# A change to a kernel

A Trainium2 kernel in raw Bass. Each change is traced through the code before it is run; then its result is given, and at the end why.

## The inputs

From the reference program:

~~~python
D_MODEL = 1024
BATCH = 1
SEQ = 1024
DEPTH = 1
DEC_BATCH = 8
DEC_SEQ = 16
PAST_LEN = 1024
CHUNK = 64
Q_BLOCK = 2 * CHUNK
N_HEADS = 16
HEAD_DIM = D_MODEL // N_HEADS
ATT_W = N_HEADS * HEAD_DIM
D_RNN = D_MODEL
RNN_BLOCKS = 16
RNN_BW = D_RNN // RNN_BLOCKS
CONV_W = 4
RG_C = 8.0
D_FF = ((8 * D_MODEL // 3 + 255) // 256) * 256
N_BRANCH = 2
N_MOD = 9
MACARON_W = 0.5
EPS = 1e-6
FGT_BIAS_INIT = 3.0
IN_COLS = 2 * D_RNN + 3 * ATT_W + N_HEADS + N_BRANCH * D_MODEL
IN_SPLITS = (D_RNN, 2 * D_RNN, 2 * D_RNN + ATT_W, 2 * D_RNN + 2 * ATT_W, 2 * D_RNN + 3 * ATT_W, 2 * D_RNN + 3 * ATT_W + N_HEADS, 2 * D_RNN + 3 * ATT_W + N_HEADS + D_MODEL)
kernel_name = 'hybrid_rglru_fox_macaron_stream_step'
~~~

The reference program's inputs, by name, type and shape:

~~~text
x_prompt: float32 [1, 1024, 1024]
x_sample: float32 [8, 16, 1024]
cache_k: float32 [1, 8, 1024, 16, 64]
cache_v: float32 [1, 8, 1024, 16, 64]
cache_logf: float32 [1, 8, 1024, 16]
state_conv: float32 [1, 8, 3, 1024]
state_rglru: float32 [1, 8, 1024]
c_prompt: float32 [1, 1024]
c_sample: float32 [8, 1024]
w_ada: float32 [1, 1024, 9216]
b_ada: float32 [1, 9216]
ffn1_norm: float32 [1, 1024]
ffn1_w1: float32 [1, 1024, 2816]
ffn1_w3: float32 [1, 1024, 2816]
ffn1_w2: float32 [1, 2816, 1024]
mix_norm: float32 [1, 1024]
w_in: float32 [1, 1024, 7184]
b_fgt: float32 [1, 16]
conv_w: float32 [1, 4, 1024]
conv_b: float32 [1, 1024]
rg_wa: float32 [1, 16, 64, 64]
rg_ba: float32 [1, 1024]
rg_wx: float32 [1, 16, 64, 64]
rg_bx: float32 [1, 1024]
rg_lam: float32 [1, 1024]
w_br_rnn: float32 [1, 1024, 1024]
w_br_att: float32 [1, 1024, 1024]
w_out: float32 [1, 1024, 1024]
ffn2_norm: float32 [1, 1024]
ffn2_w1: float32 [1, 1024, 2816]
ffn2_w3: float32 [1, 1024, 2816]
ffn2_w2: float32 [1, 2816, 1024]
final_norm: float32 [1024]
w_ada_f: float32 [1024, 2048]
b_ada_f: float32 [2048]
~~~

## The kernel

This version passes the check below. Parts that the changes do not touch are left out, as marked.

~~~python
import numpy as np
from contextlib import ExitStack
import concourse.bass as bass
from concourse import mybir
F32 = mybir.dt.float32
F32R = mybir.dt.float32r
ALU = mybir.AluOpType
ACT = mybir.ActivationFunctionType
D = 1024
TP, SB, ST = 1024, 8, 16
TS = SB * ST
T = TP + TS
PAST = 1024
H, HD = 16, 64
KT = D // 128
CH = 384
# ... lines 17 to 33 left out
def program(nc, ctx, a, o):
    def sb(stack, name, shape, dt=F32):
        return stack.enter_context(nc.sbuf_tensor(name, shape, dt))
    S = {}
# ... lines 38 to 54 left out
    def sem(name):
        name, _ = LATER.get(name, (name, 0))
        if name not in S:
            S[name] = ctx.enter_context(nc.semaphore(name))
        return S[name]
    psum = ctx.enter_context(nc.psum_tensor("psum", [128, 8 * 512], F32))
    ps = [psum[:, 512 * n:512 * n + 512] for n in range(8)]
# ... lines 62 to 183 left out
    NEWK = PAST // 128
# ... lines 185 to 223 left out
    ou = [sb(patf, f"ou{n}", [128, TP]) for n in range(2)]
# ... lines 225 to 229 left out
    before = 16 * TP + 2 * 8 * HD + 3 * 16 + 128
# ... lines 231 to 282 left out
    def mm3(eng, out, whi, wlo, ahi, alo, first, last, opens=None):
# ... lines 284 to 286 left out
        eng.matmul(out, whi, alo, start=False, stop=False)
        return eng.matmul(out, wlo, ahi, start=False, stop=last)
# ... lines 289 to 376 left out
    def setup_scalar(eng):
        eng.sem_inc(sem("proj_free"), 6)
        eng.sem_inc(sem("tok_moved"), 2)
        eng.sem_inc(sem("ri_moved"), 2)
        for n in range(2):
            eng.sem_inc(sem(f"tok_stored{n}"), 16)
            eng.sem_inc(sem(f"st_stored{n}"), 16)
            eng.sem_inc(sem(f"a_stored{n}"), 16)
# ... lines 385 to 414 left out
    def setup_gpsimd(eng):
        eng.sem_inc(sem("w_lo_done"), CREDIT)
# ... lines 417 to 420 left out
        eng.affine_select(out=ident[:], in_=ident[:], compare_op=ALU.not_equal, fill=1.0, base=0,
                          pattern=[[-1, 128]], channel_multiplier=1).then_inc(sem("const"), 1)
# ... lines 423 to 425 left out
        eng.affine_select(out=mask_f[:], in_=mask_f[:], compare_op=ALU.is_ge, fill=MASKED, base=0,
                          pattern=[[-1, 128]], channel_multiplier=1).then_inc(sem("const"), 1)
# ... lines 428 to 433 left out
        eng.affine_select(out=mask_f[0:ST, :].rearrange("p (h q) -> p h q", q=ST),
                          in_=mask_f[0:ST, :].rearrange("p (h q) -> p h q", q=ST), compare_op=ALU.not_equal,
                          fill=1.0, base=0, pattern=[[0, 8], [-1, ST]], channel_multiplier=1).then_inc(sem("const"), 1)
# ... lines 437 to 449 left out
    def setup_tensor(eng):
        eng.sem_inc(sem("w_used"), CREDIT - 1)
        eng.sem_inc(sem("x_turned"), CREDIT)
        eng.sem_inc(sem("pa_s"), 16)
# ... lines 454 to 522 left out
    def setup_vector(eng):
        eng.sem_inc(sem("x_moved"), CREDIT)
        eng.sem_inc(sem("y_free"), CREDIT)
# ... lines 526 to 602 left out
        eng.activation(stats(n, c), stats(n, c), ACT.Sqrt, scale=1.0 / D, bias=eps_col[:]).then_inc(sem("rms_ready"), 1)
# ... lines 604 to 662 left out
        bank = ps[STAT_BANKS[n][c]][:, CH // parts * part:CH // parts * (part + 1)]
        last = eng.reciprocal(bank, bank)
# ... lines 665 to 748 left out
    def wait_product(eng, f, p, w, j, s, first=False):
# ... lines 750 to 755 left out
    def wait_taken(eng, f, p, w, j, s, first=False):
# ... lines 757 to 767 left out
    def wait_step(eng, f, p, w, name, s, first=False):
# ... lines 769 to 790 left out
    def left_sum(eng, f, p, w, j, first=False):
# ... lines 792 to 800 left out
    def left_hi(eng, f, p, w, j, first=False):
# ... lines 802 to 849 left out
    def up_tensor(eng, f):
        def plain(n):
# ... lines 852 to 861 left out
            for which, bank in ((0, 2 * (n % 2)), (1, 2 * (n % 2) + 1)):
# ... lines 863 to 865 left out
                for k in range(KT):
                    opens = sem("w_used") if (n, which, k) == (0, 0, 0) else None
                    done = mm3(eng, ps[bank][:, 0:CH], whi[k], wlo[k], acts_hi[:, k, tokens_of(c)],
                               acts_lo[:, k, tokens_of(c)], k == 0, k == KT - 1, opens)
                if (n, which) == (5, 0):
                    done.then_inc(sem("w_used"), 1)
                if f == 1 and (n, which) == (0, 0):
                    norm_sum(eng, 2, 2)
            done.then_inc(sem("a_full"), 1)
        def product(p, w, j, s, first=False):
# ... lines 876 to 941 left out
        def keep(p, w, j, s, first=False):
# ... lines 943 to 946 left out
        def gate(p, j, s, first=False):
# ... lines 948 to 985 left out
        keep(0, 0, M1, 0, first=True)
        left_hi(eng, f, 0, 0, A22, first=True)
        keep(0, 0, M5, 0, first=True)
        gate(0, M2, 0, first=True)
        right_split_hi(eng, f, 1, T1)
        right_split_hi(eng, f, 1, T3)
        gate(0, M7, 0, first=True)
        right_split_hi(eng, f, 1, T2)
        right_split_hi(eng, f, 1, T4)
        gate(0, M3, 0, first=True)
        gate(0, M4, 0, first=True)
        keep(0, 0, M1, 1, first=True)
        left_hi(eng, f, 0, 1, A11)
        gate(0, M2, 1, first=True)
        left_hi(eng, f, 0, 1, A12)
        keep(0, 0, M5, 1, first=True)
        left_hi(eng, f, 0, 1, S1)
        left_hi(eng, f, 0, 1, S2)
        gate(0, M7, 1, first=True)
        left_hi(eng, f, 0, 1, S3)
        gate(0, M3, 1, first=True)
        left_hi(eng, f, 0, 1, S4)
        gate(0, M4, 1, first=True)
# ... lines 1009 to 1039 left out
        def out(p, w, j, s, other, first=False):
# ... lines 1041 to 1051 left out
        def c11(p, w, s, first=False):
# ... lines 1053 to 1055 left out
        def sum_u(p, w, s, first=False):
            wait_product(eng, f, p, w, M6, s, first)
            eng.tensor_tensor(m1[s][:], product_in(M6, s, first), m1[s][:], ALU.add).then_inc(sem("up_moved"), 1)
        def sum_v(p, w, s, first=False):
# ... lines 1060 to 1062 left out
        def sum_w(p, w, s, first=False):
            wait_product(eng, f, p, w, M7, s, first)
            eng.tensor_tensor(m1[s][:], product_in(M7, s, first), m1[s][:], ALU.add).then_inc(sem("up_step"), 1)
        def c22(p, w, s, first=False):
            wait_step(eng, f, p, w, "V", s, first)
            out(p, w, M7, s, m5[s][:], first)
        def c12(p, w, s, first=False):
            wait_product(eng, f, p, w, M3, s, first)
            out(p, w, M3, s, m5[s][:], first)
        def c21(p, w, s, first=False):
# ... lines 1073 to 1128 left out
        left_sum(eng, f, 0, 0, S1, first=True)
        left_sum(eng, f, 0, 0, S2, first=True)
# ... lines 1131 to 1138 left out
        left_sum(eng, f, 0, 0, S3, first=True)
        left_sum(eng, f, 0, 0, S4, first=True)
        right_split_lo(eng, f, 0, T4)
        c11(0, 0, 0, first=True)
        right_sum(eng, f, 1, T3)
        right_sum(eng, f, 1, T1)
        sum_u(0, 0, 0, first=True)
        right_sum(eng, f, 1, T2)
        sum_v(0, 0, 0, first=True)
        sum_w(0, 0, 0, first=True)
        c22(0, 0, 0, first=True)
        right_sum(eng, f, 1, T4)
        c12(0, 0, 0, first=True)
        right_split_lo(eng, f, 1, T1)
        c21(0, 0, 0, first=True)
        right_split_lo(eng, f, 1, T2)
        c11(0, 0, 1, first=True)
        left_sum(eng, f, 0, 1, S1)
        sum_u(0, 0, 1, first=True)
        sum_v(0, 0, 1, first=True)
        left_sum(eng, f, 0, 1, S2)
        sum_w(0, 0, 1, first=True)
        c22(0, 0, 1, first=True)
        left_sum(eng, f, 0, 1, S3)
        c12(0, 0, 1, first=True)
        left_sum(eng, f, 0, 1, S4)
        c21(0, 0, 1, first=True)
# ... lines 1166 to 1265 left out
    def load_down(eng, f, i, raw, p=None):
# ... lines 1267 to 1635 left out
    def add_gated(eng, bank, xt, d, c, gate, done, step):
# ... lines 1637 to 1642 left out
        last = eng.scalar_tensor_tensor(xt[:, d, t0:t0 + cp], bank[:, 0:cp], mods[:, gate, d, 0:1],
                                        xt[:, d, t0:t0 + cp], ALU.mult, ALU.add)
# ... lines 1645 to 1648 left out
        last.then_inc(sem(done), 1)
# ... lines 1650 to 1799 left out
        def body(i, first, last=False):
# ... lines 1801 to 1904 left out
    class Steps:
        def __init__(self, eng, name, base):
            self.eng, self.sem, self.base, self.n = eng, sem(name), base, 0
        def done(self, instruction):
# ... lines 1909 to 1913 left out
    def proj_vector(eng):
        eng.sem_inc(sem("rnn_done"), 2)
# ... lines 1916 to 1929 left out
        def body(i, first):
# ... lines 1931 to 1933 left out
            for t in range(2):
# ... lines 1935 to 1937 left out
                s.done(eng.memset(xpad[t][:, 0:PAD], 0.0))
# ... lines 1939 to 1941 left out
                s.done(eng.tensor_copy(xs_[:, :, 0:PAD], cs[:, :, :, ds(tile, 1)].rearrange("p s j n -> p s (j n)")))
                s.settle()
                for j in range(CONV_W):
                    w = channel(G_CONVW + KT * j, t)
                    for out, src in ((xc[t][:, 0:TP], xpad[t][:, j:j + TP]), (out_s, xs_[:, :, j:j + ST])):
                        if j == 0:
                            s.done(eng.tensor_scalar(out, src, w, channel(G_CONVB, t), ALU.mult, ALU.add))
                        else:
                            s.done(eng.scalar_tensor_tensor(out, src, w, out, ALU.mult, ALU.add))
# ... lines 1951 to 1956 left out
            for t in range(2):
# ... lines 1958 to 1960 left out
                s.done(eng.tensor_tensor(it[t][:], it[t][:], xc[t][:], ALU.mult))
                s.settle()
                s.done(eng.tensor_scalar(xc[t][:], rt[t][:], 1.0, None, ALU.add))
                s.settle()
                s.done(eng.reciprocal(xc[t][:], xc[t][:]))
                s.done(eng.tensor_scalar(rt[t][:], rt[t][:], -1.0, 1.0, ALU.mult, ALU.add))
                s.settle()
                s.done(eng.tensor_tensor(root, root, xc[t][:], ALU.mult))
                s.done(eng.tensor_tensor(rt[t][:], rt[t][:], xc[t][:], ALU.mult))
                s.settle()
                s.done(eng.tensor_tensor(it[t][:], it[t][:], root, ALU.mult))
                first_a, first_u = rt[t][:, TP:T:ST], it[t][:, TP:T:ST]
                s.done(eng.tensor_tensor(tmp8[t][:], first_a, h0[:].rearrange("p (s n) -> p s n", s=SB)[:, :, ds(tile, 1)].rearrange("p s n -> p (s n)"), ALU.mult))
                s.settle()
                s.done(eng.tensor_tensor(first_u, first_u, tmp8[t][:], ALU.add))
                s.done(eng.memset(first_a, 0.0))
                s.settle()
                s.done(eng.tensor_tensor_scan(xc[t][:], rt[t][:], it[t][:], 0.0, ALU.mult, ALU.add))
# ... lines 1979 to 1988 left out
    SLOTS = 12
# ... lines 1990 to 2070 left out
    def mix_tensor(eng):
# ... lines 2072 to 2106 left out
        def turn_probs(v, blocks):
            eng.wait_ge(sem("sa_exp"), v + 1)
            for kb in blocks:
                n = 128 if kb < NEWK else ST
                last = eng.transpose(psum[0:n, base + 128 * kb:base + 128 * kb + 128], sp[:, 128 * kb:128 * kb + n], ident[:])
            last.then_inc(sem("sa_pt"), 1)
        def weighted(v):
# ... lines 2114 to 2117 left out
            for kb in range(NEWK + 1):
                for p in range(4):
                    probs, val = ((spT[:, kb, 32 * p:32 * p + 32], vc[:, kb, 128 * p:128 * p + 128]) if kb < NEWK else
                                  (spT[0:ST, kb, 32 * p:32 * p + 32], vn[:, 128 * p:128 * p + 128]))
                    last = eng.matmul(psum[32 * p:32 * p + 32, base + 1280:base + 1408], probs, val,
                                      start=(kb == 0), stop=(kb == NEWK), skip_group_check=True)
# ... lines 2124 to 2127 left out
        def piece(i, s, first, last):
            u, b, g, at = unit_of(i, s)
            keys = s < WINDOWS * SLOTS
            done = not (first and s < SLOTS)
# ... lines 2132 to 2135 left out
            if done and at == 4:
                turn_probs(u - 1, (0, 1, 2, 3, 8))
            if done and at == 5:
# ... lines 2139 to 2143 left out
            if done and at == 7:
                weighted(u - 1)
            if done and at == 9:
# ... lines 2147 to 2152 left out
        def body(i, first=False, last=False):
# ... lines 2154 to 2175 left out
        body(0, first=True)
# ... lines 2177 to 2179 left out
    def mix_scalar(eng):
        def piece(i, s, first, last):
            u, b, g, at = unit_of(i, s)
            keys = s < WINDOWS * SLOTS
            done = not (first and s < SLOTS)
# ... lines 2185 to 2190 left out
            if done and at == 1:
# ... lines 2192 to 2194 left out
            if done and at == 4:
# ... lines 2196 to 2199 left out
            if done and at == 5:
# ... lines 2201 to 2203 left out
        def body(i, first=False, last=False):
# ... lines 2205 to 2226 left out
        body(0, first=True)
# ... lines 2228 to 2242 left out
        def body(i, first=False):
# ... lines 2244 to 2256 left out
        body(0, first=True)
        with eng.Fori(1, N_IT) as i:
            body(i)
    def mix_vector(eng):
# ... lines 2261 to 2264 left out
        def piece(i, s, first, last):
            u, b, g, at = unit_of(i, s)
            keys = s < WINDOWS * SLOTS
            done = not (first and s < SLOTS)
# ... lines 2269 to 2275 left out
            if done and at == 4:
# ... lines 2277 to 2281 left out
            if done and at == 8:
# ... lines 2283 to 2288 left out
            if done and at == 10:
                output(i, s // SLOTS - 1, u)
# ... lines 2291 to 2297 left out
        def output(i, w, u):
            b, g = i * 2 + w // 2, w % 2
            eng.wait_ge(sem("sa_o_turned"), u)
            out = psum[:, base + 1408:base + 1536].rearrange("p (k n) -> p k n", k=4)
            for half in range(2):
                rows = slice(64 * half, 64 * half + 64)
                last = eng.tensor_copy(att_s[rows, 4 * g:4 * g + 4, ds(b * ST, ST)], out[rows, :, ST * half:ST * half + ST])
            last.then_inc(sem("sa_out"), 1)
        def body(i, first=False, last=False):
# ... lines 2307 to 2310 left out
        body(0, first=True)
# ... lines 2312 to 2332 left out
            if j == 1:
                eng.wait_ge(sem("a_lo"), NC)
                head_loads(eng, 0, 0)
                head_bias(eng, 0, 0)
                head_values(eng, 0, 0)
            if j == 2:
                merge_loads_ahead(eng)
            for t in range(2):
                out(j, t)
                if j < 3:
                    gate_in(j + 1, t)
        eng.wait_ge(sem("state_out_ready"), 2)
        cp = o["conv_prompt"][0, 0]
        cs = o["conv_sample"][0].rearrange("s j d -> (s j) d")
        for dst, r0, r1 in ((cp, 0, 3), (cs, 3, 27), (o["rglru_prompt"][0], 27, 28), (o["rglru_sample"][0], 28, 36)):
            eng.dma_start(dst, state_out[r0:r1, :]).then_inc(sem("states_stored"), 16)
        eng.dma_start(shift_dram, state_out[64:64 + NSEQ, :]).then_inc(sem("states_stored"), 16)
    def brr_tensor(eng):
        for j in range(4):
            for n in range(6):
                t, c = n // 3, n % 3
                q = 6 * j + n
                if j == 0:
                    if n < 4:
                        eng.wait_ge(sem("proj_free"), G_BRR - 4 + n + 1 + 6)
                    if t == 0:
                        eng.wait_ge(sem("a_lo"), c + 1)
                else:
                    eng.wait_ge(sem("br_free"), q - 6 + 1)
                if n == 0:
                    wait_block(eng, B_BRR + j)
                whi, wlo = wcols(PAIR_SLOTS[j % 2][2], t)
                for k in range(KT):
                    last = mm3(eng, ps[n][:, 0:CH], whi[k], wlo[k], acts_hi[:, k, tokens_of(c)],
                               acts_lo[:, k, tokens_of(c)], k == 0, k == KT - 1,
                               sem("w_used") if (n, k) == (0, 0) else None)
                last.then_inc(sem("br_full"), 1)
            if j == 1:
                eng.wait_ge(sem("states_ready"), 2 * N_IT)
                eng.wait_ge(sem("sa_out"), UNITS)
                mods_ready(eng, 3)
                for half in range(2):
                    for k in range(4):
                        eng.transpose(ps[6 + half][0:36, 128 * k:128 * k + 128], states[:, 4 * half + k, :], ident[:])
                        last = eng.matmul(ps[6 + half][64:64 + NSEQ, 128 * k:128 * k + 128],
                                          mods[:, NORM_MODS[3][0], 4 * half + k, :], ident[:], start=True, stop=True)
                last.then_inc(sem("state_rows_turned"), 1)
    def brr_scalar(eng):
        for j in range(1, 4):
            split_hi(eng, B_BRR + j, PAIR_SLOTS[j % 2], BRR_RAWS[j % 2] + j // 2)
        eng.wait_ge(sem("state_rows_turned"), 1)
        for half in range(2):
            cols_ = slice(512 * half, 512 * half + 512)
            eng.activation(state_out[0:36, cols_], ps[6 + half][0:36, :], ACT.Copy)
            eng.activation(state_out[64:64 + NSEQ, cols_], ps[6 + half][64:64 + NSEQ, :],
                           ACT.Copy).then_inc(sem("state_out_ready"), 1)
    def brr_gpsimd(eng):
        for j in range(1, 4):
            split_lo(eng, B_BRR + j, PAIR_SLOTS[j % 2])
    def brr_vector(eng):
        for c in range(NC):
            eng.wait_ge(sem("a_hi"), c + 1)
            eng.tensor_tensor(acts_lo[:, :, tokens_of(c)], a_stage[c][:],
                              acts_hi[:, :, tokens_of(c)].bitcast(F32), ALU.subtract).then_inc(sem("a_lo"), 1)
        for j in range(4):
            for n in range(6):
                t, c = n // 3, n % 3
                eng.wait_ge(sem("br_full"), 6 * j + n + 1)
                if c == 0:
                    eng.wait_ge(sem(f"gate_loaded{t}"), 16 * (j + 1))
                eng.tensor_tensor(st[t][:, tokens_of(c)], ps[n][:, 0:CH], st[t][:, tokens_of(c)], ALU.mult).then_inc(sem("br_free"), 1)
    PAIRS = H // 2
    STEPS = 16
    QUARTERS = 8
    UNITS_BEFORE = (0, 1, 2, 3, 4, 6, 8, 10)
    HEAD_UNITS = 12
    vs_ = [v[:].rearrange("p (k n) -> p k n", n=128) for v in vs]
    pT_hi = [w[:].rearrange("p (k n) -> p k n", n=256) for w in w_hi[0:2]]
    pT_lo = [w[:].rearrange("p (k n) -> p k n", n=256) for w in w_lo[0:2]]
    def units_of(i, k):
# ... lines 2413 to 2419 stand in the diff
        v_rows = o["v_prompt"][0, 0].rearrange("(m p) h d -> p m (h d)", p=128)
        eng.dma_start(vh[hh][:], v_rows[:, :, ds(hd * 64, 64)]).then_inc(sem(f"vh_loaded{hh}"), 16)
    def head_loads(eng, i, ahead):
        for half in range(2):
            rows = slice(64 * half, 64 * half + 64)
            eng.dma_start(kf[rows, :], k_dram[ds(i * 128 + ahead * 64, 64), 0:TP]).then_inc(sem("kq_loaded"), 16)
            eng.dma_start(qf[rows, :], q_dram[ds(i * 128 + ahead * 64, 64), 0:TP]).then_inc(sem("kq_loaded"), 16)
    def att_sync(eng):
        for t in range(2):
            eng.wait_ge(sem(f"z1_stored{t}"), 64)
        eng.wait_ge(sem("states_stored"), 80)
        def keys_values(i, hh, ahead):
            hd = i * 2 + hh + ahead
            eng.wait_ge(sem("pa_split"), hd - 1 + 2)
            head_loads(eng, i, hh + ahead)
            if ahead == 2:
                eng.wait_ge(sem("v_split"), 2 * hd - 2)
            head_values(eng, hd, (hh + ahead) % 2)
        def store_inverse(i, hh):
            hd = i * 2 + hh
            eng.wait_ge(sem("rec_moved"), hd + 1)
            eng.dma_start(rec_dram[ds(hd, 1), :].rearrange("o (q p) -> q (o p)", p=128), rec_rows[:]).then_inc(sem("rec_stored"), 16)
        def load_inverse(i, hh):
            hd = i * 2 + hh
            rows = slice(64 * hh, 64 * hh + 64)
            eng.wait_ge(sem("a_lo"), NC + 1)
            eng.wait_ge(sem("pair_scaled"), i + 1)
            eng.wait_ge(sem("rec_stored"), hd * 16 + 16 + 32)
            eng.dma_start(rb[rows, :], rec_dram[ds(hd, 1), :].to_broadcast([64, TP])).then_inc(sem("rb_loaded"), 16)
        def move_low(i, hh):
            rows = slice(64 * hh, 64 * hh + 64)
            other = slice(64 - 64 * hh, 128 - 64 * hh)
            eng.wait_ge(sem("pair_split"), i + 1)
            eng.wait_ge(sem("pa_o"), i * 8 + 4 * hh + 4 + 2)
            eng.dma_start(lw[rows, :], ou[hh][other, :]).then_inc(sem(f"lw_loaded{hh}"), 16)
        def body(i, first=False, last=False):
            for hh in range(2):
                hd = i * 2 + hh
                if first and hh == 0:
                    keys_values(i, 0, 1)
                if not (last and hh == 1):
                    eng.wait_ge(sem("pa_max"), i * 16 + 8 * hh + 16)
                    head_bias(eng, hd + 1, 1 - hh)
                prev = (i if hh else i - 1, 1 - hh)
                if not (first and hh == 0):
                    store_inverse(*prev)
                    move_low(*prev)
                    load_inverse(*prev)
                if not last:
                    keys_values(i, hh, 2)
        body(0, first=True)
        with eng.Fori(1, PAIRS - 1) as i:
            body(i)
        body(PAIRS - 1, last=True)
        store_inverse(PAIRS - 1, 1)
        move_low(PAIRS - 1, 1)
        load_inverse(PAIRS - 1, 1)
    def att_tensor(eng):
        def scores(i, k):
            hh, qi = k // 8, k % 8
            keys = 128 * (qi + 1)
            if qi == 0:
                eng.wait_ge(sem("pa_split"), i * 2 + hh + 2)
            eng.wait_ge(sem("pa_max"), i * 16 + k - 2 + 1 + 16)
            lhs = q_hl[hh][:, 128 * qi:128 * qi + 128]
            for c0 in range(0, keys, 512):
                c1 = min(c0 + 512, keys)
                out = psum[:, 1024 * (k % 2) + c0:1024 * (k % 2) + c1]
                eng.matmul(out, lhs, k_hi[hh][:, c0:c1], start=True, stop=False)
                last = eng.matmul(out, lhs, k_lo[hh][:, c0:c1], start=False, stop=c1 < keys)
            last = eng.matmul(psum[:, 1024 * (k % 2) + keys - 128:1024 * (k % 2) + keys], ident_r[:], causal_r[:],
                              start=False, stop=True)
            last.then_inc(sem("pa_s"), 1)
# ... lines 2493 to 2499 stand in the diff
                for kb in range(k0, k1):
                    last = eng.transpose(ps[bank_of(k, n)][:, 128 * (kb - k0):128 * (kb - k0) + 128],
                                         pr[k % 4][:, 128 * kb:128 * kb + 128], ident[:])
                last.then_inc(sem("pa_t"), 1)
        def values(i, q, low):
            j, hh = q % 4, q // 4
            done = i * 2 * HEAD_UNITS + (HEAD_UNITS * hh + (UNITS_BEFORE + (HEAD_UNITS,))[2 * j + 2])
# ... lines 2507 to 2521 stand in the diff
            for k in range(STEPS):
                if k + 2 < STEPS:
                    scores(i, k + 2)
                elif not last:
                    scores(i + 1, k + 2 - STEPS)
                turn(i, k, first)
                if k >= 2:
                    values(i, (k - 2) // 2, k % 2 == 1)
                elif not first:
                    values(i - 1, QUARTERS - 1, k == 1)
        eng.wait_ge(sem("br_free"), 20)
        scores(0, 0)
        eng.wait_ge(sem("br_free"), 22)
        scores(0, 1)
        eng.wait_ge(sem("br_free"), 24)
        eng.wait_ge(sem("state_out_ready"), 2)
        body(0, first=True)
        with eng.Fori(1, PAIRS - 1) as i:
            body(i)
        body(PAIRS - 1, last=True)
# ... lines 2542 to 2548 stand in the diff
        eng.wait_ge(sem("pa_s"), hd * 8 + 8)
        eng.activation(k_hi[hh][:], kf[:], ACT.Copy)
        eng.activation(q_hl[hh][:], qf[:], ACT.Copy).then_inc(sem("pa_hi"), 1)
    def att_scalar(eng):
        eng.wait_ge(sem("br_full"), 24)
        eng.activation(acts_hi[:, :, TP:T], att_s[:], ACT.Copy).then_inc(sem("a_hi"), 1)
        def exp(i, k):
            hh, qi = k // 8, k % 8
            keys = 128 * (qi + 1)
            if qi == 0:
                eng.wait_ge(sem("pa_rec"), i * 2 + hh - 1 + 2)
            eng.wait_ge(sem("pa_max"), i * 16 + k + 1 + 16)
            eng.activation(pr[k % 4][:, 0:keys], pr[k % 4][:, 0:keys], ACT.Exp, bias=stat[:, k % 4, 0:1], scale=-1.0,
                           accum_out=ssum[:, hh, qi:qi + 1]).then_inc(sem("pa_exp"), 1)
        def body(i, first=False, last=False):
            if first:
                exp(i, 0)
            for k in range(STEPS):
                if k + 1 < STEPS:
                    exp(i, k + 1)
                elif not last:
                    exp(i + 1, 0)
                hh, qi = k // 8, k % 8
                q = k // 2
                for n, (e, k0, k1) in enumerate(units_of(i, k)):
                    eng.wait_ge(sem("pa_t"), e + 1)
                    if not (first and q < 2):
                        eng.wait_ge(sem("pa_vh"), i * 8 + q - 1)
                    eng.activation(pT_hi[q % 2][:, k0:k1, 128 * (qi % 2):128 * (qi % 2) + 128],
                                   ps[bank_of(k, n)][:, 0:128 * (k1 - k0)].rearrange("p (k n) -> p k n", n=128),
                                   ACT.Copy).then_inc(sem("pa_h"), 1)
                if k == 1:
                    split_head_hi(eng, i, i * 2 + 1, 1)
                if k == 9 and not last:
                    split_head_hi(eng, i, i * 2 + 2, 0)
                if k == 13 and last:
                    eng.wait_ge(sem("v_split"), 4 * PAIRS)
                    eng.wait_ge(sem("pa_s"), 16 * PAIRS + 16)
                    split_hi(eng, B_BRA, BRA_FIRST_SLOT, BRA_RAWS[0])
        body(0, first=True)
        with eng.Fori(1, PAIRS - 1) as i:
            body(i)
        body(PAIRS - 1, last=True)
        last = PAIRS - 1
        eng.wait_ge(sem("pair_scaled"), PAIRS + 1)
        eng.activation(acts_hi[:, last, 0:TP], lw[:], ACT.Copy).then_inc(sem("pair_hi"), 1)
    def split_head_lo(eng, hd, hh):
        eng.wait_ge(sem("pa_hi"), hd + 1)
        eng.tensor_tensor(k_lo[hh][:], kf[:], k_hi[hh][:].bitcast(F32), ALU.subtract).then_inc(sem("pa_k_lo"), 1)
        eng.wait_ge(sem("pa_k_lo"), hd + 1)
        low = slice(64, 128)
        eng.tensor_tensor(q_hl[hh][low, :], qf[low, :], q_hl[hh][low, :].bitcast(F32), ALU.subtract).then_inc(sem("pa_split"), 1)
        eng.wait_ge(sem("pa_split"), hd + 2)
    def split_values(eng, i, hd, hh, first=False):
        main, rest = slice(64 * hh, 64 * hh + 64), slice(64 - 64 * hh, 128 - 64 * hh)
        eng.wait_ge(sem(f"vh_loaded{hh}"), i * 16 + 16)
        if not first:
            eng.wait_ge(sem("pa_vl"), hd * 4 - 4)
        eng.tensor_tensor(vs_[hh][:, :, main], vh[hh][:], ones[:, 0:HD].unsqueeze(1).to_broadcast([128, TP // 128, HD]), ALU.mult).then_inc(sem("v_split"), 1)
        eng.wait_ge(sem("v_split"), 2 * hd + 1)
        eng.tensor_tensor(vs_[hh][:, :, rest], vh[hh][:], vs_[hh][:, :, main].bitcast(F32), ALU.subtract).then_inc(sem("v_split"), 1)
    def add_low(eng, i, hh):
        hd = i * 2 + hh
        rows = slice(64 * hh, 64 * hh + 64)
        eng.wait_ge(sem(f"lw_loaded{hh}"), i * 16 + 16)
        return eng.tensor_tensor(lw[rows, :], ou[hh][rows, :], lw[rows, :], ALU.add).then_inc(sem("pair_added"), 1)
    def scale_pair(eng, i):
        eng.wait_ge(sem("pair_added"), i * 2 + 2)
        eng.wait_ge(sem("rb_loaded"), i * 32 + 32)
        eng.tensor_tensor(lw[:], lw[:], rb[:], ALU.mult).then_inc(sem("pair_scaled"), 1)
        eng.wait_ge(sem("pair_scaled"), i + 2)
    def att_gpsimd(eng):
        eng.sem_inc(sem("pair_scaled"), 1)
        eng.sem_inc(sem("pair_split"), 1)
        eng.sem_inc(sem("pa_split"), 1)
        split_head_lo(eng, 0, 0)
        split_values(eng, 0, 0, 0, first=True)
        eng.wait_ge(sem("a_hi"), NC + 1)
        eng.wait_ge(sem("v_split"), 2)
        eng.tensor_tensor(acts_lo[:, :, TP:T], att_s[:], acts_hi[:, :, TP:T].bitcast(F32), ALU.subtract).then_inc(sem("a_lo"), 1)
        def pair(i):
            scale_pair(eng, i)
            hi = acts_hi[:, ds(i, 1), 0:TP].rearrange("p o t -> p (o t)")
            lo = acts_lo[:, ds(i, 1), 0:TP].rearrange("p o t -> p (o t)")
            eng.tensor_copy(hi, lw[:]).then_inc(sem("pair_hi"), 1)
            eng.wait_ge(sem("pair_hi"), i + 1)
            eng.tensor_tensor(lo, lw[:], hi.bitcast(F32), ALU.subtract).then_inc(sem("pair_split"), 1)
        def body(i, first=False, last=False):
            split_head_lo(eng, i * 2 + 1, 1)
            split_values(eng, i, i * 2 + 1, 1, first=first)
            if not first:
                eng.wait_ge(sem("v_split"), i * 4 + 4)
                add_low(eng, i - 1, 1)
                pair(i - 1)
                eng.wait_ge(sem("pair_split"), i + 1)
            if not last:
                split_head_lo(eng, i * 2 + 2, 0)
                split_values(eng, i + 1, i * 2 + 2, 0)
            if not last:
                eng.wait_ge(sem("v_split"), i * 4 + 6)
            add_low(eng, i, 0)
            if not last:
                eng.wait_ge(sem("pair_added"), i * 2 + 1)
        body(0, first=True)
        with eng.Fori(1, PAIRS - 1) as i:
            body(i)
        body(PAIRS - 1, last=True)
# ... lines 2656 to 2662 stand in the diff
        eng.wait_ge(sem("states_stored"), 80)
        def maxima(i, k):
            hh, qi = k // 8, k % 8
            keys = 128 * (qi + 1)
            eng.wait_ge(sem("pa_s"), i * 16 + k + 1 + 16)
            if qi == 0:
                eng.wait_ge(sem(f"kbias_loaded{hh}"), i * 16 + 16)
            eng.memset(wait_marks[:, k % 4:k % 4 + 1], 0.0)
            eng.tensor_tensor_reduce(pr[k % 4][:, 0:keys], psum[:, 1024 * (k % 2):1024 * (k % 2) + keys],
                                     kbias[hh][:, 0:keys], 1.0, 3e38, ALU.add, ALU.min, stat[:, k % 4, 0:1]).then_inc(sem("pa_max"), 1)
        def rec_out(hd, bank):
            eng.wait_ge(sem("rec_stored"), hd * 16 + 32)
            eng.tensor_copy(rec_rows[:], bank[0:8, 384:512]).then_inc(sem("rec_moved"), 1)
        def lows(i, k, first):
            qi, q = k % 8, k // 2
            for n, (e, k0, k1) in enumerate(units_of(i, k)):
                eng.wait_ge(sem("pa_h"), e + 1)
                if not (first and q < 2):
                    eng.wait_ge(sem("pa_vl"), i * 8 + q - 1)
                if k == 10 or (k == 2 and not first):
                    rec_out(i * 2 + k // 10 - 1, ps[bank_of(k, n)])
                cols_ = slice(128 * (qi % 2), 128 * (qi % 2) + 128)
                eng.tensor_tensor(pT_lo[q % 2][:, k0:k1, cols_],
                                  ps[bank_of(k, n)][:, 0:128 * (k1 - k0)].rearrange("p (k n) -> p k n", n=128),
                                  pT_hi[q % 2][:, k0:k1, cols_].bitcast(F32), ALU.subtract).then_inc(sem("pa_l"), 1)
        def output(i, q, first=False):
            hh, j = q // 4, q % 4
# ... lines 2690 to 2711 stand in the diff
                    inverse(i - 1, 1)
        maxima(0, 0)
        maxima(0, 1)
        body(0, first=True)
        with eng.Fori(1, PAIRS - 1) as i:
            body(i)
# ... lines 2718 to 2726 stand in the diff
        eng.wait_ge(sem("pair_hi"), PAIRS)
        eng.tensor_tensor(acts_lo[:, last, 0:TP], lw[:], acts_hi[:, last, 0:TP].bitcast(F32), ALU.subtract).then_inc(sem("pair_split"), 1)
    def pair_block(name):
        w = kview(a[name][0])
        return lambda j: w[:, :, 256 * j:256 * j + 256]
    def merge_loads_ahead(eng):
        load_block(eng, B_BRA, PAIR_SLOTS[0], pair_block("w_br_att")(0))
    def merge_sync(eng):
        eng.wait_ge(sem("pa_vl"), 8 * PAIRS)
        load_block(eng, B_BRA + 1, PAIR_SLOTS[1], pair_block("w_br_att")(1))
        def gate(q):
            n = merge_order(B_BRA, q // 6)[q % 6]
            tile, c = q // 6 * 2 + n // 3, n % 3
            if q >= 2:
                eng.wait_ge(sem("m_free"), q - 1)
            eng.dma_start(gb_t[q % 2][:], gb_dram[128 * tile:128 * tile + 128, tokens_of(c)]).then_inc(sem(f"gate_loaded{q % 2}"), 16)
        def z_in(d):
            eng.dma_start(zt[d][:], z1_dram[128 * d:128 * d + 128, :]).then_inc(sem("z1_loaded" if d < 3 else "z1_rest_loaded"), 16)
        gate(0)
        for d in range(3):
            z_in(d)
        eng.wait_ge(sem("pair_split"), PAIRS + 1)
        gate(1)
        z_in(3)
        load_block(eng, B_BRA + 2, PAIR_SLOTS[0], pair_block("w_br_att")(2))
        z_in(4)
        gate(2)
        gate(3)
        for d in range(5, KT):
            z_in(d)
        for q in range(4, 24):
            gate(q)
            if q == 6:
                load_block(eng, B_BRA + 3, PAIR_SLOTS[1], pair_block("w_br_att")(3))
            if q in (12, 18):
                j = q // 6 - 2
                load_block(eng, B_OUT + j, PAIR_SLOTS[j], pair_block("w_out")(j))
            if q == 13:
                eng.dma_start(x[:].rearrange("p k t -> p (k t)"), x_dram).then_inc(sem("x_again"), 16)
        for j in (2, 3):
            load_block(eng, B_OUT + j, PAIR_SLOTS[j % 2], pair_block("w_out")(j))
    def merge_order(block0, j):
        by_chunk = (block0, j) in ((B_BRA, 3), (B_OUT, 0), (B_OUT, 3))
        return (0, 3, 1, 4, 2, 5) if by_chunk else tuple(range(6))
    def merge_tensor(eng):
        for block0, done in ((B_BRA, "m_free"), (B_OUT, "o_free")):
            for j in range(4):
                for at, n in enumerate(merge_order(block0, j)):
                    t, c = n // 3, n % 3
                    if block0 == B_OUT and j == 0:
                        eng.wait_ge(sem("m_free"), 18 + at + 1)
                        if t == 0:
                            eng.wait_ge(sem("z_lo"), 8 * c + 8)
                    elif j == 0:
                        if at == 0:
                            eng.wait_ge(sem("pair_split"), PAIRS)
                            eng.wait_ge(sem("a_lo"), NC + 1)
                        if at == 4:
                            eng.wait_ge(sem("rec_moved"), 2 * PAIRS)
                    else:
                        eng.wait_ge(sem(done), 6 * (j - 1) + merge_order(block0, j - 1).index(n) + 1)
                    if at == 0:
                        wait_block(eng, block0 + j)
                    late = (block0, j) == (B_BRA, 0)
                    whi, wlo = wcols(BRA_FIRST_SLOT[2] if late else PAIR_SLOTS[j % 2][2], t)
                    for k in range(KT - late):
                        last = mm3(eng, ps[n][:, 0:CH], whi[k], wlo[k], acts_hi[:, k, tokens_of(c)],
                                   acts_lo[:, k, tokens_of(c)], k == 0, k == KT - 1,
                                   sem("w_used") if (at, k) == (0, 0) else None)
                    if late and at == 5:
                        eng.wait_ge(sem("pair_split"), PAIRS + 1)
                        for g in range(6):
                            whi, wlo = wcols(BRA_FIRST_SLOT[2], g // 3)
                            last = mm3(eng, ps[g][:, 0:CH], whi[KT - 1], wlo[KT - 1], acts_hi[:, KT - 1, tokens_of(g % 3)],
                                       acts_lo[:, KT - 1, tokens_of(g % 3)], False, True)
                            last.then_inc(sem("m_full"), 1)
                    if not late:
                        last.then_inc(sem("m_full"), 1)
                    if (block0, j) == (B_OUT, 3) and at in (2, 4):
                        norm_sum(eng, 2, at // 2 - 1)
# ... lines 2807 to 2987 left out
~~~

## The check

Each version is built for the chip and then run in the instruction-level simulator with its race detector on. The run must end, and the outputs must be finite and agree with the reference within bounds. A version can fail by a data race, a semaphore race, a deadlock, NaN or inf, wrong values, a read of memory that it has not written, or a refusal by the build. The simulator fills memory that was never written with NaN and refuses most reads of bytes that still belong to an earlier tile. The race detector takes semaphore waits and drains, with what follows from them, as order. Queue order serves between TensorE's matmuls and transposes, except in the row-tile case below; on another engine it does not order a compute instruction's write after an earlier compute instruction's read, whatever the distance. It also counts as data races, when nothing orders them, two engines on one PSUM bank and 32-partition quadrant, reads included; two matmuls from different row tiles of one tiling mode into one bank and quadrant; and two Pool instructions in which different Q7 cores both read or both write the same 16 partitions, the cores being counted from each operand's start partition. A wait on an engine's compute instruction covers its earlier compute instructions. Most reads of SBUF or PSUM bytes last written under another tensor's name are refused, padding included.

## Change 1, to the kernel above

~~~diff
--- before.py
+++ after.py
@@ -2413,7 +2413,9 @@
         first = i * 2 * HEAD_UNITS + (HEAD_UNITS * (k // 8) + UNITS_BEFORE[k % 8])
         return [(first + n, 4 * n, min(4 * n + 4, k % 8 + 1)) for n in range(k % 8 // 4 + 1)]
     def bank_of(k, n):
-        return 4 + (UNITS_BEFORE[k % 8] + n) % 2
+        return (4, 5, 7)[(UNITS_BEFORE[k % 8] + n) % 3]
+    def value_bank(q):
+        return ps[6][:, 256 * (q % 2):256 * (q % 2) + 256]
     def head_bias(eng, hd, hh):
         eng.dma_start(kbias[hh][:], bias_dram[ds(hd, 1), :].to_broadcast([128, TP])).then_inc(sem(f"kbias_loaded{hh}"), 16)
     def head_values(eng, hd, hh):
@@ -2493,7 +2495,7 @@
         def turn(i, k, first):
             eng.wait_ge(sem("pa_exp"), i * 16 + k + 1)
             for n, (e, k0, k1) in enumerate(units_of(i, k)):
-                eng.wait_ge(sem("pa_l"), e - 1 + 2)
+                eng.wait_ge(sem("pa_l"), e - 2 + 3)
                 if k == 10 or (k == 2 and not first):
                     eng.wait_ge(sem("pa_rec"), i * 2 + k // 10 + 2)
                     eng.transpose(ps[bank_of(k, n)][0:8, 384:512], srec[:, 1 - k // 10, :], ident[:])
@@ -2507,15 +2509,15 @@
             if not low:
                 if j == 0:
                     eng.wait_ge(sem("v_split"), i * 4 + 2 * hh + 2)
-                eng.wait_ge(sem("pa_o"), i * 8 + q - 2 + 1 + 2)
+                eng.wait_ge(sem("pa_o"), i * 8 + q - 1 + 1 + 2)
                 eng.wait_ge(sem("pa_h"), done)
             else:
-                eng.wait_ge(sem("pa_l"), done + 2)
+                eng.wait_ge(sem("pa_l"), done + 3)
             probs = (pT_lo if low else pT_hi)[q % 2]
             n = 2 * j + 2
             for kb in range(n):
                 q0 = 128 if kb == n - 1 else 0
-                last = eng.matmul(ps[6 + q % 2][:, q0:256], vs_[hh][:, kb, :], probs[:, kb, q0:256],
+                last = eng.matmul(value_bank(q)[:, q0:256], vs_[hh][:, kb, :], probs[:, kb, q0:256],
                                   start=(not low and kb == 0), stop=(low and kb == n - 1))
             last.then_inc(sem("pa_vl" if low else "pa_vh"), 1)
         def body(i, first=False, last=False):
@@ -2542,7 +2544,7 @@
         values(PAIRS - 1, QUARTERS - 1, False)
         values(PAIRS - 1, QUARTERS - 1, True)
         eng.wait_ge(sem("pa_rec"), 2 * PAIRS + 2)
-        eng.wait_ge(sem("pa_l"), PAIRS * 2 * HEAD_UNITS + 2)
+        eng.wait_ge(sem("pa_l"), PAIRS * 2 * HEAD_UNITS + 3)
         eng.transpose(ps[4][0:8, 384:512], srec[:, 1, :], ident[:]).then_inc(sem("state_rows_turned"), 1)
     def split_head_hi(eng, i, hd, hh):
         eng.wait_ge(sem("kq_loaded"), hd * 64 + 64)
@@ -2656,7 +2658,7 @@
         split_lo(eng, B_BRA, BRA_FIRST_SLOT)
     def att_vector(eng):
         eng.sem_inc(sem("pa_max"), 16)
-        eng.sem_inc(sem("pa_l"), 2)
+        eng.sem_inc(sem("pa_l"), 3)
         eng.sem_inc(sem("pa_o"), 2)
         eng.sem_inc(sem("pa_rec"), 2)
         eng.sem_inc(sem("rec_stored"), 32)
@@ -2690,22 +2692,22 @@
             eng.wait_ge(sem("pa_vl"), i * 8 + q + 1)
             if j == 0 and not first:
                 eng.wait_ge(sem("pair_added"), i * 2 + hh - 1)
-            eng.tensor_copy(ou[hh][:, 256 * j:256 * j + 256], ps[6 + q % 2][:, 0:256]).then_inc(sem("pa_o"), 1)
+            eng.tensor_copy(ou[hh][:, 256 * j:256 * j + 256], value_bank(q)).then_inc(sem("pa_o"), 1)
         def inverse(i, hh):
             hd = i * 2 + hh
             eng.wait_ge(sem("pa_exp"), i * 16 + 8 * hh + 8)
             eng.reciprocal(srec[:, hh, :], ssum[:, hh, :]).then_inc(sem("pa_rec"), 1)
         def body(i, first=False, last=False):
             for k in range(STEPS):
+                if k in (0, 2) and not first:
+                    output(i - 1, k // 2 + 6)
+                if k >= 4 and k % 2 == 0:
+                    output(i, (k - 4) // 2, first)
                 if k + 2 < STEPS:
                     maxima(i, k + 2)
                 elif not last:
                     maxima(i + 1, k + 2 - STEPS)
                 lows(i, k, first)
-                if k in (0, 2) and not first:
-                    output(i - 1, k // 2 + 6)
-                if k >= 4 and k % 2 == 0:
-                    output(i, (k - 4) // 2, first)
                 if k == 8:
                     inverse(i, 0)
                 if k == 0 and not first:
@@ -2718,9 +2720,9 @@
         body(PAIRS - 1, last=True)
         last = PAIRS - 1
         inverse(last, 1)
+        output(last, 6)
         eng.wait_ge(sem("state_rows_turned"), 2)
         rec_out(2 * PAIRS - 1, ps[4])
-        output(last, 6)
         output(last, 7)
         add_low(eng, last, 1)
         scale_pair(eng, last)
~~~

### Trace

1. The hunks in order.
- `bank_of` rotates over banks 4, 5, 7; new `value_bank(q)` gives the 256-column halves of bank 6.
- `turn` waits `pa_l >= e - 2 + 3`.
- `values` waits `pa_o >= i*8 + q - 1 + 1 + 2` and `pa_l >= done + 3`, and writes `value_bank(q)`.
- The PE tail waits for `PAIRS * 2 * HEAD_UNITS + 3`.
- `att_vector` credits `pa_l` with 3.
- `output` reads `value_bank(q)`; in `body` it moves ahead of `maxima` and `lows`.
- In the vector tail, `output(last, 6)` moves ahead of the `state_rows_turned` wait.

2. Rotation. `UNITS_BEFORE` plus n numbers a head's units 0 to 11: steps 0 to 3 own 0, 1, 2, 3; step 4 owns 4, 5; step 7 owns 10, 11. `HEAD_UNITS` is 12, divisible by 3, so the bank is (4, 5, 7)[e % 3] across heads and pairs. Unit 11 is in bank 7 and unit 12 in bank 4. Each bank returns after exactly three units.

3. Is unit e's transpose ordered behind the readers of unit e-3? With credit 3, `pa_l >= e + 1` needs e-2 completed lows, thus units 0 to e-3. For e=0, 1, 2 the credit suffices. For e=3 it needs unit 0, the last user of bank 4. For e=24 it needs 22 completions, up to unit 21, also bank 4. The vector low read waits for `pa_h`, so the scalar read of that bank is done too. Two units may be in flight behind e, in the two other banks, so no bank and quadrant is shared.

4. The looser wait might uncover `pT_hi`: the scalar engine overwrites it at step k while vector once read it in step k-4. The scalar waits `pa_t >= e + 1`, which carries lows through e-3. The tightest case is k=4: unit 4 carries units 0 and 1, and step 0 owns unit 0. For k=5, unit 6 carries units through 3, and step 1 owns unit 1. At k=8, unit 12 carries through 9, and step 4 owns 4 and 5. The `pa_vh` wait covers the high matmuls. Closed by the unit counts.

5. Reciprocal rows. The transpose goes to columns 384:512 at k=2 or 10, local unit 2, bank 7. That unit has `k1 = 3`, so its blocks end at column 384. `rec_out` uses the same `bank_of(k, n)` and precedes the low subtraction that increments `pa_l`. The next bank-7 unit, local 5, waits for that increment. The final transpose uses `ps[4]` after all 192 lows, at 195, and `rec_out(2 * PAIRS - 1, ps[4])` reads it after `state_rows_turned` reaches 2.

6. Do both halves of bank 6 collide or clear each other's bits? The Trainium skill's PSUM page says a first matmul clears bits over the whole 2 KiB bank in the quadrants written, and that two engines may not share a bank and quadrant at once. `pa_o` starts at 2; output q-1 of pair i brings it to i*8 + q + 2, exactly the new wait. So matmul q starts after the vector read of q-1. The vector reads q only after `pa_vl >= i*8 + q + 1`, after low q, and matmul q+1 waits for that read. One group is open at a time, and kb=0 opens all 256 columns since n is at least 2. For q=0 in the first pair, the wait is 2, met by the credit.

7. Can the tighter chain deadlock? Take vector step k=8. `output(i, 2)` needs low 2 on PE at step 7. PE step 7 needs `scores(i, 9)`, for which `pa_max` covers maxima 7, done at vector step 5; `turn(7)`, whose exp needs maxima 7, and whose lows lag three units; and low 2, which needs lows through step 5. Vector has done lows through 7. High 2 at PE step 6 needs output 1, which vector issues at the start of its step 6 and which waits only for low 1 at PE step 5. No edge points back.

8. First trips and pair crossing. In pair 0, step 4 gives output 0, after PE step 3. Step 0 of pair 1 begins with `output(0, 6)`, needing low 6 at PE step 15 of pair 0; its `scores(1, 1)` needs maxima 15, done at vector step 13. Step 2 begins with `output(0, 7)`, needing low 7 at PE step 1. The scalar's exp there needs maxima issued one or two vector steps earlier.

9. `output(i, 4)` at step 12 also waits `pair_added >= 2i`. That needs `move_low(i-1, 1)`, which needs output 7 at step 2 and `rec_moved` 2i from step 2's `rec_out`. `output(i, 0)` waits for 2i-1, fed by output 3 of the previous pair. Neither needs maxima or lows that the move postponed.

10. Moved maxima and `pr[(k+2) % 4]`: it overwrites what `turn(k-2)` read. Vector has still passed `lows(k-1)` before it, whose `pa_h` follows `pa_t`. Unchanged.

11. Tail. PE's `values(7, False)` waits `pa_o >= 56 + 7 + 2 = 65`. Vector reaches 65 with output 6, now ahead of `state_rows_turned`, and `inverse(last, 1)` comes first, giving `pa_rec` 18. PE then does low 7 and the final transpose; vector goes on to `rec_out` and output 7. No cycle.

12. Neighbouring users. Bank 7 first receives a transpose after `state_out_ready` 2, so the scalar read of banks 6 and 7 is over. The merge takes bank 4 after `rec_moved` 16 and bank 5 after all lows. Bank 6's last read precedes vector's increment of `pair_split`, which the merge awaits before its final projection blocks.

13. `sem` renames through `LATER`, whose table is left out. Whether `pa_l`'s end value of 195 enters an offset there cannot be read; the printed lines show no such use.

14. Forecast: the riskiest access is the matmul into one half of bank 6 beside vector's read of the other half. It is closed by `eng.wait_ge(sem("pa_o"), i * 8 + q - 1 + 1 + 2)`. The three-bank rotation is closed by the credit of 3. A pass is expected, with the hidden renaming as the remaining doubt.

Verdict before the run: it passes the check (chance of passing: 89 in 100).

### Result

The version passed the check. It also gave the right result on a Trainium2 chip.

## Why change 1 passed

A near version failed with a data race:

~~~text
PsumBankConflict: PSUM bank conflict (core 0): DVE READ(psum) and the earlier PE WRITE(psum) both use PSUM bank 6, partitions 0-31, and nothing orders them: the earlier instruction is PE instruction #12180 and engine DVE is only synchronized with PE instructions through #12176.
Prior Instruction I-13523 :  PE Matmult out=[dt.float32@psum_set+3456:[[4096, 128], [1, 128]]] in=[dt.float32r@w_hi1_set+896:[[2048, 128], [1, 128]], dt.float32r@vs0_set+384:[[1024, 128], [1, 128]]] start_tensor_calc=False stop_tensor_calc=False tile_size=(128, 128) tile_position=(0, 0)  update:S[pa_vh]++1
[cut]
~~~

From that version to this one:

~~~diff
--- before.py
+++ after.py
@@ -2510,5 +2510,5 @@
                 if j == 0:
                     eng.wait_ge(sem("v_split"), i * 4 + 2 * hh + 2)
-                eng.wait_ge(sem("pa_o"), i * 8 + q - 2 + 1 + 2)
+                eng.wait_ge(sem("pa_o"), i * 8 + q - 1 + 1 + 2)
                 eng.wait_ge(sem("pa_h"), done)
             else:
@@ -2700,4 +2700,8 @@
         def body(i, first=False, last=False):
             for k in range(STEPS):
+                if k in (0, 2) and not first:
+                    output(i - 1, k // 2 + 6)
+                if k >= 4 and k % 2 == 0:
+                    output(i, (k - 4) // 2, first)
                 if k + 2 < STEPS:
                     maxima(i, k + 2)
@@ -2705,8 +2709,4 @@
                     maxima(i + 1, k + 2 - STEPS)
                 lows(i, k, first)
-                if k in (0, 2) and not first:
-                    output(i - 1, k // 2 + 6)
-                if k >= 4 and k % 2 == 0:
-                    output(i, (k - 4) // 2, first)
                 if k == 8:
                     inverse(i, 0)
@@ -2721,7 +2721,7 @@
         last = PAIRS - 1
         inverse(last, 1)
+        output(last, 6)
         eng.wait_ge(sem("state_rows_turned"), 2)
         rec_out(2 * PAIRS - 1, ps[4])
-        output(last, 6)
         output(last, 7)
         add_low(eng, last, 1)
~~~

The easiest break is bank 6. `value_bank` puts even and odd `q` in its two halves, so PE could write one half while DVE reads the other. The message and the Trainium skill's PSUM page count a conflict by bank and quadrant, not by address.

`eng.wait_ge(sem("pa_o"), i * 8 + q - 1 + 1 + 2)` prevents it. With credit 2, output q-1 brings `pa_o` to i*8 + q + 2, exactly the awaited value. In the other direction, `output` waits for `pa_vl`. One accumulation group is therefore open at a time.

The near version waited one lower, so output q-1 could still be pending. Its PE write is at psum+3456 = 6*512 + 256 + 128: the odd half, block 3 of `vs0`, which fits the last high matmul of q = 1. The DVE read is likely output 0, and #12176 likely the last transpose of step 4; the message names neither.

The tighter wait also needs the tail's new order. `values(PAIRS - 1, QUARTERS - 1, False)` waits for 65, which `output(last, 6)` supplies. Left behind `eng.wait_ge(sem("state_rows_turned"), 2)`, it would close a cycle, because PE raises that semaphore only after those values (not run).

Banks 4, 5, 7 return every three units, and credit 3 makes unit e wait for low e-3.

The trace in hindsight. The forecast was right. Step 6 decided it, with the exact `pa_o` count; step 11 closed the tail with 65. The counts in steps 3 and 4 (e-2 lows; units 0 to 9 at k=8) and 195 in step 5 hold when recounted.

Step 12's "before its final projection blocks" is true but loose. The wait for `PAIRS + 1` stands in the first block, (B_BRA, 0), at `at == 5`, before the `KT - 1` matmuls. The bank 6 conclusion is unaffected.

Step 13 rested on the left-out `LATER` table; the pass settles that no renaming breaks this version. Step 11 found no cycle but did not say that the old tail order would have made one.

To carry over. When two accumulators move into halves of one PSUM bank, check that each matmul group waits for the other half's last read, by bank and quadrant, and then recheck the last trip, where the tighter wait may need a read issued before another engine's signal.
